# A change to a kernel

A Trainium2 kernel in Tile for eight cores. Each change is traced through the code before it is run; then its result is given, and at the end why.

## The inputs

From the reference program:

~~~python
D_MODEL = 1024
BATCH = 1
SEQ = 1024
DEPTH = 1
MIX_WIDTH = D_MODEL
POOL_WIDTH = D_MODEL // 4
POOL_WINDOWS = (2, 4, 8, 16)
POOL_GROUP = POOL_WIDTH // len(POOL_WINDOWS)
HEAD_DIM = 64
ATTN_WIDTH = MIX_WIDTH - POOL_WIDTH
N_HEADS = ATTN_WIDTH // HEAD_DIM
DILATED_CONFIGS = ((128, 1), (512, 4), (2048, 16))
BLOCK = 128
ROPE_THETA = 10000.0
IN_WIDTH = POOL_WIDTH + 3 * ATTN_WIDTH
_FF_RAW = -(-8 * D_MODEL // 3)
D_FF = ((_FF_RAW + 255) // 256) * 256
EPS = 1e-6
kernel_name = "hybrid_pool_dilated_attn_block"
_drawn_inputs = setup_float32
def setup_float32(seed: int = 0) -> dict:
    key = jax.random.key(0)
    ks = jax.random.split(key, 13)
    f32 = jnp.float32
    nrm = lambda k, shape, s: jax.random.normal(k, shape, f32) * s
    return {
        "x": jax.random.normal(ks[0], (BATCH, SEQ, D_MODEL), f32),
        "ln_pre_mix": 1.0 + nrm(ks[1], (DEPTH, D_MODEL), 0.05),
        "w_in": nrm(ks[2], (DEPTH, D_MODEL, IN_WIDTH), D_MODEL ** -0.5),
        "w_pool": nrm(ks[3], (DEPTH, len(POOL_WINDOWS), POOL_GROUP, POOL_GROUP), POOL_GROUP ** -0.5),
        "pool_scale": 1.0 + nrm(ks[4], (DEPTH, POOL_WIDTH), 0.1),
        "w_out": nrm(ks[5], (DEPTH, MIX_WIDTH, D_MODEL), MIX_WIDTH ** -0.5),
        "ln_post_mix": 1.0 + nrm(ks[6], (DEPTH, D_MODEL), 0.05),
        "ln_pre_ffn": 1.0 + nrm(ks[7], (DEPTH, D_MODEL), 0.05),
        "w_gate": nrm(ks[8], (DEPTH, D_MODEL, D_FF), D_MODEL ** -0.5),
        "w_up": nrm(ks[9], (DEPTH, D_MODEL, D_FF), D_MODEL ** -0.5),
        "w_down": nrm(ks[10], (DEPTH, D_FF, D_MODEL), D_FF ** -0.5),
        "ln_post_ffn": 1.0 + nrm(ks[11], (DEPTH, D_MODEL), 0.05),
    }
def setup_float32(seed=0):
    import zlib
    import numpy as np
    out = dict(_drawn_inputs(seed))
    spreads = {}
    factors = {}
    for name, (base, spread) in spreads.items():
        noise = np.random.default_rng([zlib.crc32(name.encode()), seed]).standard_normal(out[name].shape)
        drawn = base * np.exp(spread * noise) if base else spread * noise
        out[name] = __import__('jax').numpy.asarray(drawn.astype(out[name].dtype))
    for name, factor in factors.items():
        out[name] = (out[name] * factor).astype(out[name].dtype)
    return out
def setup_inputs():
    return {k: jnp.asarray(v).astype(jnp.bfloat16) for k, v in setup_float32(0).items()}
~~~

## The kernel

This version passes the check below.

~~~python
import math
import ml_dtypes
import numpy as np
import concourse.bass as bass
from concourse import mybir
from concourse.replica_groups import get_cc_xor_peer_info
BF = mybir.dt.bfloat16
F32 = mybir.dt.float32
ALU = mybir.AluOpType
ACT = mybir.ActivationFunctionType
NB = ml_dtypes.bfloat16
G8 = [list(range(8))]
NEG = -1.0e30
DFF = 2816
FC = DFF // 8
CT = (128, 128, 96)
PACE = 3
def input_shard_spec():
    a = ("core_a", "core_b", "hbm")
    return {
        "w_gate": (None, None, a),
        "w_up": (None, None, a),
        "w_pool": (None, ("core_a", "core_b"), None, None),
        "pool_scale": (None, ("core_a", "core_b")),
    }
def _count(d):
    c = ((d >= 0) & (d <= 128)).astype(np.int64)
    c += (d >= 0) & (d <= 512) & (d % 4 == 0)
    c += (d >= 0) & (d % 16 == 0)
    return c
def _log_factors():
    l2, l3 = 8 * math.log(2.0), 8 * math.log(3.0)
    best = None
    for i in range(128):
        a = 1.0 + i / 128.0
        b2 = float(np.float32(l2 / a).astype(NB))
        b3 = float(np.float32(l3 / a).astype(NB))
        e = max(abs(a * b2 - l2), abs(a * b3 - l3))
        if best is None or e < best[0]:
            best = (e, a, b2, b3)
    return best[1:]
def _tables():
    a, b2, b3 = _log_factors()
    val = np.array([NEG, 0.0, b2, b3])
    hard = np.array([NEG, 0.0, 0.0, 0.0])
    p = np.arange(128)
    eye = np.eye(128)
    common = {}
    common["ident"] = eye
    t64 = p % 64
    common["pair"] = (t64[:, None] == t64[None, :]) / 1024.0
    common["aid"] = a * eye
    common["nid"] = -eye
    common["pair4"] = (p[:, None] % 32 == p[None, :] % 32) / 1024.0
    m = np.arange(512)
    common["lba"] = val[_count(m[None, :] - p[:, None])]
    common["mba"] = hard[_count(p[:, None] + 384 - m[None, :])]
    common["mca"] = hard[_count(512 + 4 * (p[:, None] % 32 + 96 - np.arange(224)[None, :]))]
    def far(a):
        cnt = _count(512 + 4 * (a[None, :] - p[:, None]))
        return val[np.where((a[None, :] < 32) & (p[:, None] >= 96), 0, cnt)]
    common["lca"] = far(p)
    pos = np.arange(1024)
    freqs = 10000.0 ** (-np.arange(32) * (2.0 / 64))
    ang = pos[:, None] * freqs[None, :]
    cc = np.concatenate([np.cos(ang), np.cos(ang)], 1).reshape(8, 128, 64).transpose(1, 0, 2).reshape(128, 512)
    ss = np.concatenate([-np.sin(ang), np.sin(ang)], 1).reshape(8, 128, 64).transpose(1, 0, 2).reshape(128, 512)
    common["cc"] = cc
    common["ss"] = ss
    per = []
    for pid in range(8):
        g, b = pid // 2, pid % 2
        fp = np.arange(64)
        tl = 64 * (fp // 32) + 32 * b + fp % 32
        d = {}
        d["sel"] = (p[:, None] == tl[None, :]).astype(float)
        rel = np.arange(4)
        q = (128 * rel[:, None] + tl[None, :]).reshape(-1)
        qq = np.concatenate([256 + tl, 384 + tl])
        u = np.arange(64)
        au = 32 * (u // 16) + 16 * (u % 16 // 8) + 8 * b + u % 8
        win = (2, 4, 8, 16)[g]
        bc = ((p[:, None] <= tl[None, :]) & (p[:, None] > tl[None, :] - win)).astype(float)
        same = (p[:, None] == tl[None, :]).astype(float)
        d["bc0"] = bc / np.minimum(tl + 1, win)[None, :] - same
        d["bc"] = bc / win - same
        d["bp"] = ((p[:, None] - 128) > (tl[None, :] - win)).astype(float) / win
        d["mbb"] = hard[_count(qq[:, None] - m[None, :])]
        d["lbb"] = val[_count(q[None, :] - p[:, None])]
        d["mcb"] = hard[_count(512 + 4 * (au[p % 32][:, None] + 64 - np.arange(192)[None, :]))]
        d["lcb"] = far(au)
        per.append(d)
    def pack(d):
        off, o = {}, 0
        for k, v in d.items():
            off[k] = (o, v.shape[1])
            o += v.shape[1]
        return np.concatenate([v for v in d.values()], 1).astype(np.float32).astype(NB), off
    ca, coff = pack(common)
    pa = [pack(d) for d in per]
    return ca, coff, np.stack([x[0] for x in pa]), pa[0][1]
def kernel(tc, ins, outs):
    nc = tc.nc
    out = outs[0]
    cnp, coff, pnp, poff = _tables()
    ctab = nc.inline_tensor(cnp, name="ctab")
    ptab = nc.inline_tensor(pnp, name="ptab")
    x = ins["x"][0]
    ET = mybir.EngineType
    with (
        tc.manual_schedule(engines={ET.SP, ET.PE}),
        tc.sbuf_pool(name="const", bufs=1) as cp,
        tc.sbuf_pool(name="work", bufs=2) as wp,
        tc.sbuf_pool(name="pp", bufs=4) as ppool,
        tc.psum_pool(name="psw", bufs=5) as psw,
        tc.psum_pool(name="pst", bufs=1) as pst,
        tc.psum_pool(name="psv", bufs=2) as psv,
    ):
        def W(dt=F32, cols=512):
            return psw.tile([128, cols], dt, name="w", tag="w")
        def T(dt=F32, cols=512):
            return pst.tile([128, cols], dt, name="t", tag="t")
        ct = cp.tile([128, cnp.shape[1]], BF, name="ct")
        pt = cp.tile([128, pnp.shape[2]], BF, name="pt")
        def C(k):
            o, n = coff[k]
            return ct[:, o:o + n]
        def P(k):
            o, n = poff[k]
            return pt[:, o:o + n]
        w1 = cp.tile([128, 8, 448], BF, name="w1")
        g1 = cp.tile([128, 8], BF, name="g1")
        xo = cp.tile([128, 2, 512], BF, name="xo")
        gpm = cp.tile([128, 512], BF, name="gpm")
        gpf = cp.tile([128, 512], BF, name="gpf")
        gpf4 = cp.tile([128, 256], BF, name="gpf4")
        x24 = cp.tile([128, 2, 256], F32, name="x24")
        g2 = cp.tile([128, 8], BF, name="g2")
        wpool = cp.tile([64, 64], BF, name="wpool")
        psc = cp.tile([128, 1], BF, name="psc")
        psc32 = cp.tile([128, 1], F32, name="psc32")
        wo = cp.tile([128, 8, 1024], BF, name="wo")
        wgu = cp.tile([128, 8, 2 * FC], BF, name="wgu")
        wd = cp.tile([128, 8, 3, 1024], BF, name="wd")
        xt = cp.tile([128, 4, 1024], BF, name="xt")
        SYNC = mybir.DependencyInfo(mybir.DependencyClass.Sync, mybir.DependencyReason.SCHED_ONLY)
        paced = []
        def load(o, i, pace=PACE):
            d = nc.sync.dma_start(out=o, in_=i)
            if pace and len(paced) >= pace:
                tc.add_manual_dep(d.ins, paced[-pace].ins.name, SYNC, reason="pace")
            paced.append(d)
            return d
        def load_c(k0, k1, **kw):
            a, b = coff[k0][0], coff[k1][0] + coff[k1][1]
            load(ct[:, a:b], ctab[:, a:b], **kw)
        def load_x(t, eng=None):
            if eng is None:
                load(xt[:, t, :], x[128 * t:128 * t + 128, :], pace=False)
            else:
                eng.dma_start(out=xt[:, t, :], in_=x[128 * t:128 * t + 128, :])
        load_c("ident", "pair", pace=False)
        load_x(0, nc.scalar)
        nc.scalar.dma_start(out=g1[:], in_=ins["ln_pre_mix"][0].rearrange("(k p) -> p k", p=128))
        nc.scalar.preload_act_table_set("natural_log_exp_and_others")
        pid = nc.sync.partition_id()
        grp = pid // 2
        def load_p(k0, k1, **kw):
            a, b = poff[k0][0], poff[k1][0] + poff[k1][1]
            load(pt[:, a:b], ptab[bass.ds(pid, 1), :, a:b].rearrange("a p f -> (a p) f"), **kw)
        def load_w(slot, col):
            load(w1[:, :, slot * 64:(slot + 1) * 64],
                 ins["w_in"][0][:, bass.ds(col, 64)].rearrange("(k p) n -> p k n", p=128), pace=False)
        def load_xo(h):
            for n in range(2):
                load(xo[64 * n:64 * n + 64, h, :],
                     x[512 * h:512 * h + 512, n * 512:(n + 1) * 512][bass.ds(pid * 64, 64)], pace=False)
        load_w(0, pid * 64 + 256)
        load_w(1, pid * 64 + 1024)
        load_w(2, grp * 64 + 768)
        load_w(3, grp * 64 + 1536)
        load_x(1)
        load_xo(1)
        load_w(4, pid * 64 + 1792)
        load_w(5, grp * 64 + 2304)
        load_w(6, grp * 64)
        load_c("cc", "ss", pace=False)
        load_x(2)
        load_x(3)
        load_p("sel", "sel", pace=False)
        load_c("aid", "pair4", pace=False)
        load_c("mba", "mba", pace=False)
        load_p("bc0", "bp", pace=False)
        load_p("mbb", "mbb", pace=False)
        nc.scalar.dma_start(out=wpool[:], in_=ins["w_pool"][0, 0])
        nc.scalar.dma_start(out=psc[64:128, :], in_=ins["pool_scale"][0].rearrange("(p o) -> p o", o=1))
        load_c("lba", "lba", pace=False)
        load_p("lbb", "lbb", pace=False)
        load(g2[:], ins["ln_pre_ffn"][0].rearrange("(k p) -> p k", p=128), pace=False)
        load_c("mca", "lca", pace=False)
        load_p("mcb", "lcb", pace=False)
        load_xo(0)
        for n in range(2):
            load(gpm[64 * n:64 * n + 64, :], ins["ln_post_mix"][0:1, n * 512:(n + 1) * 512].broadcast_to([64, 512]))
        wout = ins["w_out"][0]
        for q in range(4):
            load(wo[0:64, 2 * q:2 * q + 2, :], wout[256 + 128 * q:384 + 128 * q, :].rearrange("(k p) n -> p k n", p=64))
        for q in range(2):
            load(wo[64:128, 2 * q:2 * q + 2, :], wout[768 + 128 * q:896 + 128 * q, :].rearrange("(k p) n -> p k n", p=64))
        for q in range(2):
            load(wo[64:128, 4 + 2 * q:6 + 2 * q, :], wout[128 * q:128 + 128 * q, :].rearrange("(k p) n -> p k n", p=64))
        for q in range(2):
            for nm, a, b, o in (("w_gate", 0, FC, 0), ("w_up", 0, FC - 32, FC + 32), ("w_up", FC - 32, FC, FC)):
                load(wgu[:, 4 * q:4 * q + 4, o:o + b - a], ins[nm][0][512 * q:512 * q + 512, a:b].rearrange("(k p) n -> p k n", p=128), pace=2)
        def load_wd(r0, r1, after=None):
            for r in range(r0, r1):
                base = ins["w_down"][0][r * FC:(r + 1) * FC, :]
                for c, m in enumerate(CT):
                    d = load(wd[0:m, r, c, :], base[c * 128:c * 128 + m, :], pace=2 if after is None else 3)
                    if after is not None and r == r0 and c == 0:
                        tc.add_manual_dep(d.ins, after.ins.name, SYNC, reason="load order")
        def load_gpf():
            for n in range(2):
                load(gpf[64 * n:64 * n + 64, :], ins["ln_post_ffn"][0:1, n * 512:(n + 1) * 512].broadcast_to([64, 512]))
            for n in range(4):
                load(gpf4[32 * n:32 * n + 32, :], ins["ln_post_ffn"][0:1, n * 256:(n + 1) * 256].broadcast_to([32, 256]))
        load_wd(0, 3)
        gm05 = cp.tile([128, 64], F32, name="gm05")
        nc.gpsimd.memset(gm05[:], -0.5)
        pairf = cp.tile([128, 128], F32, name="pairf")
        idf = cp.tile([128, 64], F32, name="idf")
        idp = cp.tile([128, 128], F32, name="idp")
        pair4f = cp.tile([128, 128], F32, name="pair4f")
        kq = cp.tile([65, 3, 1024], BF, name="kq")
        kqb = cp.tile([65, 512], BF, name="kqb")
        QA, KA, KB = 0, 1, 2
        vv = cp.tile([128, 8, 5, 64], BF, name="vv")
        nc.gpsimd.memset(kq[64:65, KA:KB + 1, :], 1.0)
        nc.gpsimd.memset(vv[:, :, 1, :], 1.0)
        vc = cp.tile([128, 4, 3, 64], BF, name="vc")
        nc.gpsimd.memset(vc[:, :, 1, :], 1.0)
        act = cp.tile([128, 2, 3, 512], BF, name="act")
        nc.gpsimd.memset(act[96:128, :, 2, :], 0.0)
        hT = [[cp.tile([128, 8, 256], BF, name=f"hT{h}{q}") for q in range(2)] for h in range(2)]
        KORD = (0, 1, 4, 5, 2, 3, 6, 7)
        def rpow(src, n=1):
            e = wp.tile([128, n], F32, name="re", tag=f"re{n}", bufs=4)
            r = wp.tile([128, n], F32, name="rr", tag=f"rr{n}", bufs=4)
            with tc.high_priority():
                nc.vector.tensor_scalar(out=e[:], in0=src, scalar1=1e-6, scalar2=None, op0=ALU.add)
                nc.gpsimd.tensor_tensor(out=r[:], in0=e[:], in1=gm05[:, 0:n], op=ALU.pow)
            return r
        sq = []
        def ssq(src):
            junk = wp.tile([128, 1024], BF, name="junkr", tag="junkr", bufs=1)
            s = wp.tile([128, 1], F32, name="rs", tag="rs", bufs=4)
            sq.append(nc.scalar.activation(out=junk[:, 0:src.shape[1]], in_=src, func=ACT.Square, accum_out=s[:]))
            return s
        warm = cp.tile([128, 512], BF, name="warm")
        nc.vector.memset(warm[:], 0.0)
        def warmup(n, ps=None):
            if ps is None:
                ps = W()
            for _ in range(n):
                nc.tensor.matmul(ps[:], warm[:, 0:128], warm[:], start=True, stop=True)
        rtok = cp.tile([128, 8], F32, name="rtok")
        xT = [hT[0][q][:].rearrange("p r f -> p (r f)").rearrange("p (k t) -> p k t", k=4) for q in range(2)]
        def hslice(h, k):
            return hT[h][k % 4 // 2][:].rearrange("p r (j n t) -> p r j n t", j=2, n=2)[:, :, k % 2, k // 4, :]
        def tnorm(t):
            s = ssq(xt[:, t, :])
            e = wp.tile([128, 1], F32, name="se", tag="se", bufs=4)
            nc.vector.tensor_scalar(out=e[:], in0=s[:], scalar1=1.0 / 1024.0, scalar2=1e-6, op0=ALU.mult, op1=ALU.add)
            nc.gpsimd.tensor_tensor(out=rtok[:, t:t + 1], in0=e[:], in1=gm05[:, 0:1], op=ALU.pow)
        def xpose(t):
            ps = W(BF, 1024)
            for k in range(8):
                nc.tensor.transpose(ps[:, k * 128:(k + 1) * 128], xt[:, t, k * 128:(k + 1) * 128], C("ident"))
            i = t % 4
            for q in range(2):
                nc.vector.tensor_mul(
                    out=xT[q][:, :, 128 * i:128 * i + 128],
                    in0=ps[:, 512 * q:512 * q + 512].rearrange("p (k t) -> p k t", k=4),
                    in1=g1[:, 4 * q:4 * q + 4].unsqueeze(2).broadcast_to([128, 4, 128]))
        qks = {}
        def pmm(ps, t, c0, c1):
            h, i = t // 4, t % 4
            for k in range(8) if h == 0 else KORD:
                f = dict(start=(k == 0), stop=(k == 7))
                if h == 0:
                    nc.tensor.matmul(ps[:, 0:c1 - c0], xT[k // 4][:, k % 4, 128 * i:128 * i + 128], w1[:, k, c0:c1], **f)
                else:
                    for r in range(2):
                        nc.tensor.matmul(ps[64 * r:64 * r + 64, 0:c1 - c0], hslice(1, k)[:, 2 * i + r, :], w1[:, k, c0:c1], **f)
        def pscale(t):
            return rtok[:, t:t + 1] if t < 4 else 1.0
        def projq(t):
            ps = W()
            pmm(ps, t, 0, 256)
            pr = wp.tile([128, 256], BF, name="pr", tag="pr")
            nc.scalar.activation(out=pr[:], in_=ps[:, 0:256], func=ACT.Copy, scale=pscale(t))
            t1 = wp.tile([128, 4, 64], BF, name="t1", tag="t1")
            t2 = wp.tile([128, 4, 64], BF, name="t2", tag="t2")
            qk = wp.tile([128, 4, 64], BF, name="qk", tag="qk", bufs=3)
            pr4 = pr[:].rearrange("p (h d) -> p h d", h=4)
            ccb = C("cc")[:, t * 64:(t + 1) * 64].unsqueeze(1).broadcast_to([128, 4, 64])
            nc.gpsimd.tensor_mul(out=t1[:], in0=pr4, in1=ccb)
            for hf in range(2):
                ssb = C("ss")[:, t * 64 + 32 * hf:t * 64 + 32 * hf + 32].unsqueeze(1).broadcast_to([128, 4, 32])
                nc.vector.tensor_mul(out=t2[:, :, 32 * hf:32 * hf + 32], in0=pr4[:, :, 32 - 32 * hf:64 - 32 * hf], in1=ssb)
            nc.vector.tensor_add(out=qk[:], in0=t1[:], in1=t2[:])
            qks[t] = qk
        def projv(t):
            ps = W()
            pmm(ps, t, 256, 448)
            nc.scalar.activation(out=vv[:, t, 0:5:2, :], in_=ps[:, 0:192].rearrange("p (a b) -> p a b", a=3),
                                 func=ACT.Copy, scale=pscale(t))
        pre = {}
        def pre1():
            ps = T()
            nc.tensor.matmul(ps[:, 0:1], pairf[:], pre["s"][:], start=True, stop=True)
            r = rpow(ps[:, 0:1])
            hb = wp.tile([128, 512], BF, name="xg", tag="xg")
            nc.vector.tensor_scalar(out=hb[:], in0=xo[:, 1, :], scalar1=r[:], scalar2=None, op0=ALU.mult)
            pre["hb"] = hb
        def pre2():
            ps = W(BF, 1024)
            for j in range(4):
                nc.tensor.transpose(ps[:, j * 128:(j + 1) * 128], pre["hb"][:, j * 128:(j + 1) * 128], C("ident"))
            for q in range(2):
                nc.vector.tensor_mul(
                    out=h2s[1][q][:].rearrange("p (j n t) -> p j n t", j=2, n=2),
                    in0=ps[:, 256 * q:256 * q + 256].rearrange("p (j n t) -> p j n t", j=2, n=2),
                    in1=g1[:].rearrange("p (n j) -> p j n", n=2)[:, 2 * q:2 * q + 2].unsqueeze(3).broadcast_to([128, 2, 2, 64]))
        def proj(t):
            projq(t)
            projv(t)
        def flip(t):
            qk = qks.pop(t)
            pq = W()
            for i, (hh, rhs, n) in enumerate(((0, C("ident"), 128), (1, C("ident"), 128), (3, C("ident"), 128), (2, P("sel"), 64))):
                nc.tensor.matmul(pq[0:64, i * 128:i * 128 + n], qk[:, hh, :], rhs, start=True, stop=True)
            nc.scalar.copy(out=kq[0:64, :, t * 128:(t + 1) * 128], in_=pq[0:64, 0:384].rearrange("p (a b) -> p a b", a=3))
            nc.scalar.copy(out=kqb[0:64, t * 64:(t + 1) * 64], in_=pq[0:64, 384:448])
        mxh = cp.tile([128, 16], BF, name="mxh")
        nats = {}
        def natmm(key, lhsT, kslot, k0, n):
            ps = W()
            nc.tensor.matmul(ps[:, 0:n], lhsT, kq[0:64, kslot, k0:k0 + n], start=True, stop=True)
            nats[key] = ps
        def nattr(key, bias, n, col):
            ps = nats.pop(key)
            jk = wp.tile([128, 512], BF, name="jk", tag="jk", bufs=1)
            nc.vector.tensor_tensor_reduce(
                out=jk[:, 0:n], in0=ps[:, 0:n], in1=bias, scale=1.0,
                scalar=accs.pop(key, NEG), op0=ALU.add, op1=ALU.max, accum_out=mxh[:, col:col + 1])
        def byclass(ap):
            return ap.rearrange("p (a c) -> p c a", c=4)
        def maxfar(lhsT, kslot, bias, acc):
            ps = W()
            for c in range(4):
                nc.tensor.matmul(ps[32 * c:32 * c + 32, 0:128], byclass(lhsT)[:, c], byclass(kq[0:64, kslot, 0:512])[:, c],
                                 start=True, stop=True, tile_position=(0, 32 * c))
            jk = wp.tile([128, 512], BF, name="jk", tag="jk", bufs=1)
            nc.vector.tensor_tensor_reduce(
                out=jk[:, 0:128], in0=ps[:, 0:128], in1=bias, scale=1.0,
                scalar=NEG, op0=ALU.add, op1=ALU.max, accum_out=acc)
        accs = {}
        farmax = cp.tile([128, 6], F32, name="farmax")
        farnat = cp.tile([128, 6], F32, name="farnat")
        SLOT = {("A", 4): 0, ("A", 5): 1, ("B", 2): 2, ("A", 6): 3, ("A", 7): 4, ("B", 3): 5}
        def fA(i):
            j = SLOT["A", i]
            maxfar(kq[0:64, QA, i * 128:(i + 1) * 128], KA, C("mca")[:, 96 - 32 * (i - 4):224 - 32 * (i - 4)], farmax[:, j:j + 1])
        def fB(u):
            j = SLOT["B", u]
            maxfar(kqb[0:64, u * 128:(u + 1) * 128], KB, P("mcb")[:, 64 - 64 * (u - 2):192 - 64 * (u - 2)], farmax[:, j:j + 1])
        def unclass(*keys):
            js = [SLOT[k] for k in keys]
            a, b = js[0], js[-1] + 1
            ps = T()
            nc.tensor.matmul(ps[:, 0:b - a], idp[:], farmax[:, a:b], start=True, stop=True)
            with tc.high_priority():
                nc.vector.tensor_copy(out=farnat[:, a:b], in_=ps[:, 0:b - a])
            for k, j in zip(keys, js):
                accs[k] = farnat[:, j:j + 1]
        def rangeA(i):
            k0 = 384 if i == 4 else 512 * (i // 4)
            return k0, 128 * (i + 1) - k0
        def rangeB(u):
            k0 = 384 if u == 2 else 512 * (u // 2)
            return k0, 256 * (u + 1) - k0
        def nA(i):
            k0, n = rangeA(i)
            natmm(("A", i), kq[0:64, QA, i * 128:(i + 1) * 128], KA, k0, n)
        def nB(u):
            k0, n = rangeB(u)
            natmm(("B", u), kqb[0:64, u * 128:(u + 1) * 128], KB, k0, n)
        def tA(i):
            n = rangeA(i)[1]
            nattr(("A", i), C("mba")[:, 512 - n:512], n, i)
        def tB(u):
            n = rangeB(u)[1]
            nattr(("B", u), P("mbb")[:, 512 - n:512], n, 8 + u)
        def mA(i):
            nA(i)
            tA(i)
        def mB(u):
            nB(u)
            tB(u)
        def vperm():
            ps = W()
            for c in range(4):
                for t in range(4):
                    nc.tensor.matmul(ps[32 * t:32 * t + 32, 128 * c:128 * c + 128], byclass(C("ident"))[:, c], vv[:, t, 0:3:2, :],
                                     start=True, stop=True, tile_position=(0, 32 * t))
            nc.scalar.copy(out=vc[:, :, 0:3:2, :], in_=ps[:].rearrange("p (c a d) -> p c a d", c=4, a=2))
        def rows(h):
            row = W()
            for i in range(4):
                nc.tensor.matmul(row[64:65, i * 128:(i + 1) * 128], mxh[:, 4 * h + i:4 * h + i + 1], C("nid"), start=True, stop=True)
            nc.scalar.copy(out=kq[64:65, QA, 512 * h:512 * h + 512], in_=row[64:65, :])
            row = W()
            for u in range(2):
                nc.tensor.matmul(row[64:65, u * 128:(u + 1) * 128], mxh[:, 8 + 2 * h + u:9 + 2 * h + u], C("nid"), start=True, stop=True)
            nc.vector.tensor_copy(out=kqb[64:65, 256 * h:256 * h + 256], in_=row[64:65, 0:256])
        class Attn:
            def __init__(self, h, send):
                self.h, self.send = h, send
                self.nj = 4 * h + 4
                self.oa = psv.tile([128, 512], F32, name="oa", tag="v")
                self.ob = psv.tile([128, 512], F32, name="ob", tag="v")
                self.p = {}
            def sfar(self):
                sa, sb = W(), W()
                nc.tensor.matmul(sa[:], C("aid"), C("lca").unsqueeze(1).broadcast_to([128, 4, 128]), start=True, stop=False)
                for c in range(4):
                    nc.tensor.matmul(sa[:, 128 * c:128 * c + 128], byclass(kq[:, KA, 0:512])[:, c], byclass(kq[:, QA, 512:1024])[:, c], start=False, stop=(c == 3))
                nc.tensor.matmul(sb[:, 0:256], C("aid"), P("lcb").unsqueeze(1).broadcast_to([128, 4, 64]), start=True, stop=False)
                for c in range(4):
                    nc.tensor.matmul(sb[:, 64 * c:64 * c + 64], byclass(kq[:, KB, 0:512])[:, c], byclass(kqb[:, 256:512])[:, c], start=False, stop=(c == 3))
                pa = ppool.tile([128, 768], BF, name="pa", tag="pa")
                nc.scalar.activation(out=pa[:, 0:512], in_=sa[:], func=ACT.Exp, scale=0.125)
                nc.scalar.activation(out=pa[:, 512:768], in_=sb[:, 0:256], func=ACT.Exp, scale=0.125)
                self.p["far"] = pa
            def vfar(self):
                pa = self.p.pop("far")
                for c in range(4):
                    nc.tensor.matmul(byclass(self.oa[:])[:, c], vc[:, c, 0:2, :], pa[:, 128 * c:128 * c + 128], start=(c == 0), stop=False)
                for c in range(4):
                    nc.tensor.matmul(byclass(self.ob[:, 0:256])[:, c], vc[:, c, 1:3, :], pa[:, 512 + 64 * c:576 + 64 * c], start=(c == 0), stop=False)
            def s(self, j):
                h = self.h
                lo = 128 * max(0, j - 4 * h)
                hi = 128 if j < 4 * h else 512
                na, m0 = hi - lo, max(0, 512 * h - 128 * j)
                nb, lb, mb0 = na // 2, lo // 2, m0 // 2
                one = na + nb <= 512
                sa = W()
                sb = sa[:, na:na + nb] if one else W()[:, 0:nb]
                nc.tensor.matmul(sa[:, 0:na], C("aid"), C("lba")[:, m0:m0 + na], start=True, stop=False)
                nc.tensor.matmul(sa[:, 0:na], kq[:, KA, j * 128:(j + 1) * 128], kq[:, QA, 512 * h + lo:512 * h + hi], start=False, stop=True)
                nc.tensor.matmul(sb, C("aid"), P("lbb")[:, mb0:mb0 + nb], start=True, stop=False)
                nc.tensor.matmul(sb, kq[:, KB, j * 128:(j + 1) * 128], kqb[:, 256 * h + lb:256 * h + lb + nb], start=False, stop=True)
                pa = ppool.tile([128, 768], BF, name="pa", tag="pa")
                nc.scalar.activation(out=pa[:, 0:na + nb if one else na], in_=sa[:, 0:na + nb if one else na], func=ACT.Exp, scale=0.125)
                if not one:
                    nc.scalar.activation(out=pa[:, na:na + nb], in_=sb, func=ACT.Exp, scale=0.125)
                self.p[j] = (pa, lo, na)
            def v(self, j):
                pa, lo, na = self.p.pop(j)
                a, b = j == 0, j == self.nj - 1
                nb, lb = na // 2, lo // 2
                nc.tensor.matmul(self.oa[:, lo:lo + na], vv[:, j, 0:2, :], pa[:, 0:na], start=a, stop=b)
                nc.tensor.matmul(self.ob[:, lb:lb + nb], vv[:, j, 1:3, :], pa[:, na:na + nb], start=a, stop=b)
            def fin(self):
                sA, sB, _ = self.send
                oa, ob = self.oa, self.ob
                rd = wp.tile([128, 512], F32, name="rd", tag="rd")
                with tc.high_priority():
                    nc.scalar.activation(out=rd[64:128, :], in_=oa[64:128, :], func=ACT.Ln)
                    first = nc.scalar.activation(out=rd[64:128, :], in_=rd[64:128, :], func=ACT.Exp, scale=-1.0)
                    nc.vector.tensor_mul(out=sA[0:64].rearrange("p s t -> p (s t)"), in0=oa[0:64, :], in1=rd[64:128, :])
                second = nc.scalar.activation(out=rd[0:64, 0:256], in_=ob[0:64, 0:256], func=ACT.Ln)
                tc.add_manual_dep(second.ins, first.ins.name, NOSYNC, reason="engine order")
                nc.scalar.activation(out=rd[0:64, 0:256], in_=rd[0:64, 0:256], func=ACT.Exp, scale=-1.0)
                nc.vector.tensor_mul(out=sB[64:128].rearrange("p s t -> p (s t)"), in0=ob[64:128, 0:256], in1=rd[0:64, 0:256])
        pool_d = {}
        def pool_a(h):
            ps = W()
            for i in range(4):
                t = 4 * h + i
                nc.tensor.matmul(ps[0:64, i * 64:(i + 1) * 64], vv[:, t, 4, :], P("bc0") if t == 0 else P("bc"), start=True, stop=(t == 0))
                if t > 0:
                    nc.tensor.matmul(ps[0:64, i * 64:(i + 1) * 64], vv[:, t - 1, 4, :], P("bp"), start=False, stop=True)
            dt = wp.tile([64, 256], BF, name="dt", tag="dt")
            nc.scalar.copy(out=dt[:], in_=ps[0:64, 0:256])
            pool_d[h] = dt
        def pool_b(h):
            py = W()
            nc.tensor.matmul(py[64:128, 0:256], wpool[:], pool_d[h][:], start=True, stop=True)
            nc.scalar.activation(out=sends[h][2][64:128].rearrange("p s t -> p (s t)"), in_=py[64:128, 0:256],
                                 func=ACT.Copy, scale=psc32[64:128, :])
        sends = [(cp.tile([128, 8, 64], BF, name=f"sA{h}"), cp.tile([128, 8, 32], BF, name=f"sB{h}"),
                  cp.tile([128, 8, 32], BF, name=f"sC{h}")) for h in range(2)]
        LA = [cp.tile([128, 8, 64], BF, name=f"LA{h}") for h in range(2)]
        x2s = [cp.tile([128, 512], F32, name=f"x2{h}") for h in range(2)]
        h2s = [[cp.tile([128, 256], BF, name=f"h2{h}{q}") for q in range(2)] for h in range(2)]
        rc2 = [cp.tile([128, 8, 3, 64], BF, name=f"rc2{h}") for h in range(2)]
        yos = [cp.tile([128, 512], BF, name=f"yo{h}") for h in range(2)]
        NOSYNC = mybir.DependencyInfo(mybir.DependencyClass.NoSync, mybir.DependencyReason.DATA)
        sent = []
        def send(cc, *args, **kw):
            inc = cc.remote_dma_broadcast_einops(*args, **kw)
            t = cc.last_trigger
            if sent:
                tc.add_manual_dep(t.ins, sent[-1].ins.name, NOSYNC, reason="send order")
            sent.append(t)
            return inc
        def exch1(h):
            sA, sB, sC = sends[h]
            L = LA[h]
            lv = L[64:128].rearrange("p (x g) (m f) -> p x (g m) f", x=2, m=2)
            with tc.collective(replica_groups=G8, shared_outs=[L[:]], sems=1, stream="mix") as cc:
                inc = send(cc, lv[:, 1], sC[64:128], remote_sem=cc.sems[0], rearrange="R p S f -> S p R f")
                inc += send(cc, L[0:64], sA[0:64], remote_sem=cc.sems[0], rearrange="R p S f -> S p R f")
                inc += send(cc, lv[:, 0], sB[64:128], remote_sem=cc.sems[0], rearrange="R p S f -> S p R f")
                cc.wait_inc(cc.sems[0], inc, acquire=[L[:]])
        class Post:
            def __init__(self, h):
                self.h = h
            def mm(self, k0=0, k1=8):
                L = LA[self.h]
                if k0 == 0:
                    self.ps = psv.tile([128, 512], F32, name="pm", tag="v")
                ps = self.ps
                for k in range(k0, k1):
                    for n in range(2):
                        nc.tensor.matmul(ps[64 * n:64 * n + 64, :], L[:, k, :], wo[:, k, n * 512:(n + 1) * 512], start=(k == 0), stop=(k == 7))
                if k1 < 8:
                    return
                with tc.high_priority():
                    self.s = ssq(ps[:])
                self.gp = wp.tile([128, 512], F32, name="gp", tag="gp")
                nc.vector.tensor_mul(out=self.gp[:], in0=ps[:], in1=gpm[:])
            def n1(self):
                ps = T()
                nc.tensor.matmul(ps[:, 0:1], pairf[:], self.s[:], start=True, stop=True)
                r = rpow(ps[:, 0:1])
                x2 = x2s[self.h]
                with tc.high_priority():
                  nc.vector.scalar_tensor_tensor(out=x2[:], in0=self.gp[:], scalar=r[:], in1=xo[:, self.h, :], op0=ALU.mult, op1=ALU.add)
                with tc.high_priority():
                    self.s2 = ssq(x2[:])
                if self.h == 1:
                    order["act"] = sq[-1]
                self.xb = wp.tile([128, 512], BF, name="xb", tag="xg")
                with tc.high_priority():
                    nc.gpsimd.tensor_copy(out=self.xb[:], in_=x2[:])
            def n2(self):
                ps = T()
                nc.tensor.matmul(ps[:, 0:1], pairf[:], self.s2[:], start=True, stop=True)
                r2 = rpow(ps[:, 0:1])
                self.dg = wp.tile([128, 128], BF, name="dg", tag="dg")
                with tc.high_priority():
                    nc.vector.tensor_scalar(out=self.dg[:], in0=C("ident"), scalar1=r2[:], scalar2=None, op0=ALU.mult)
            def n3(self):
                pt2 = W()
                for j in range(4):
                    nc.tensor.matmul(pt2[:, j * 128:(j + 1) * 128], self.xb[:, j * 128:(j + 1) * 128], self.dg[:], start=True, stop=True)
                with tc.high_priority():
                    for q in range(2):
                        self.last = nc.vector.tensor_mul(
                            out=h2s[self.h][q][:].rearrange("p (j n t) -> p j n t", j=2, n=2),
                            in0=pt2[:, 256 * q:256 * q + 256].rearrange("p (j n t) -> p j n t", j=2, n=2),
                            in1=g2[:].rearrange("p (n j) -> p j n", n=2)[:, 2 * q:2 * q + 2].unsqueeze(3).broadcast_to([128, 2, 2, 64]))
                if self.h == 1:
                    order["dve"] = self.last
        def exch2(h):
            with tc.collective(replica_groups=G8, shared_outs=[hT[h][0][:], hT[h][1][:]], sems=2, stream="ag") as cc:
                for q in range(2):
                    inc = send(cc, hT[h][q][:], h2s[h][q][:], remote_sem=cc.sems[q], repeat="R p f -> S p R f")
                    cc.wait_inc(cc.sems[q], inc, acquire=[hT[h][q][:]])
        order = {}
        def ordered(eng, d):
            if eng in order:
                tc.add_manual_dep(d.ins, order.pop(eng).ins.name, NOSYNC, reason="engine order")
        class FF:
            def __init__(self, h):
                self.h = h
                self.steps = self.run()
            def go(self, n=999):
                for _ in range(n):
                    if next(self.steps, None) is None:
                        return
            def run(self):
                h, open_ = self.h, {}
                for kind, c, k0, k1 in (("g", 0, 0, 4), ("u", 0, 0, 4), ("g", 0, 4, 8), ("u", 0, 4, 8), ("g", 1, 0, 8), ("u", 1, 0, 8), ("g", 2, 0, 8), ("u", 2, 0, 8)):
                    m = CT[c]
                    if k0 == 0:
                        open_[kind] = W()
                    ps = open_[kind]
                    o = 128 * c if kind == "g" else FC + 32 + 128 * c
                    for k in KORD[k0:k1]:
                        f = dict(start=(k == 0), stop=(k == 7))
                        if kind == "u" and c == 2:
                            for r in range(2):
                                nc.tensor.matmul(ps[64 * r:64 * r + 64, 0:256], wgu[:, k, 2 * FC - 64:2 * FC], hslice(h, k)[:, 4 * r:4 * r + 4, :], **f)
                        else:
                            nc.tensor.matmul(ps[:], wgu[:, k, o:o + 128], hslice(h, k), **f)
                        if k == 7:
                            if kind == "g":
                                sg = wp.tile([128, 512], BF, name="sg", tag="sg")
                                ordered("act", nc.scalar.activation(out=sg[0:m, :], in_=ps[0:m, :], func=ACT.Silu))
                                if c == 2:
                                    nc.vector.tensor_mul(out=act[64:96, h, c, :], in0=ps[96:128, :], in1=sg[64:96, :])
                            elif c < 2:
                                ordered("dve", nc.vector.tensor_mul(out=act[:, h, c, :], in0=ps[:], in1=sg[:]))
                            else:
                                for r in range(2):
                                    nc.vector.tensor_mul(out=act[0:64, h, c, 256 * r:256 * r + 256], in0=ps[64 * r:64 * r + 64, 0:256], in1=sg[0:64, 256 * r:256 * r + 256])
                        yield 1
        def exch3(h):
            with tc.collective(replica_groups=G8, shared_outs=[rc2[h][:]], sems=1, stream="act") as cc:
                inc = send(cc,
                    rc2[h][:], act[:, h].rearrange("p c (s t) -> p c s t", t=64), remote_sem=cc.sems[0], rearrange="R p c S t -> S p R c t")
                cc.wait_inc(cc.sems[0], inc, acquire=[rc2[h][:]])
        class Down:
            def __init__(self, h):
                self.h = h
            def mm(self, r0=0, r1=8):
                h = self.h
                if r0 == 0:
                    self.ps = W()
                ps = self.ps
                for r in range(r0, r1):
                    for c, m in enumerate(CT):
                        for n in range(2):
                            nc.tensor.matmul(ps[64 * n:64 * n + 64, :], rc2[h][0:m, r, c, :], wd[0:m, r, c, n * 512:(n + 1) * 512],
                                             start=(r == 0 and c == 0), stop=(r == 7 and c == 2))
                if r1 < 8:
                    return
                self.s = ssq(ps[:])
                self.gp = wp.tile([128, 512], F32, name="gp", tag="gp")
                nc.vector.tensor_mul(out=self.gp[:], in0=ps[:], in1=gpf[:])
            def n1(self):
                ps = T()
                nc.tensor.matmul(ps[:, 0:1], pairf[:], self.s[:], start=True, stop=True)
                r = rpow(ps[:, 0:1])
                nc.vector.scalar_tensor_tensor(out=yos[self.h][:], in0=self.gp[:], scalar=r[:], in1=x2s[self.h][:], op0=ALU.mult, op1=ALU.add)
        def exch4(h):
            gat = hT[h]
            allgather(gat[:], yos[h][:])
            ov = out[0, 512 * h:512 * h + 512, :].rearrange("(r t) (n f) -> t r n f", t=64, n=2)
            for n in range(2):
                nc.sync.dma_start(out=ov[:, :, n, :], in_=gat[64 * n:64 * n + 64])
        def spread():
            for sc in range(2):
                for n in range(4):
                    p0 = 64 * (n // 2) + 32 * sc
                    nc.sync.dma_start(out=x24[32 * n:32 * n + 32, sc, :], in_=x2s[1][p0:p0 + 32, 256 * (n % 2):256 * (n % 2) + 256])
        class Tail:
            def __init__(self, sc):
                self.sc = sc
            def mm(self, r0=0, r1=8):
                sc = self.sc
                if r0 == 0:
                    self.ps = W()
                ps = self.ps
                for r in range(r0, r1):
                    for c, m in enumerate(CT):
                        for n in range(4):
                            nc.tensor.matmul(ps[32 * n:32 * n + 32, 0:256], rc2[1][0:m, r, c, 32 * sc:32 * sc + 32], wd[0:m, r, c, n * 256:(n + 1) * 256],
                                             start=(r == 0 and c == 0), stop=(r == 7 and c == 2), tile_position=(0, 32 * n))
                if r1 < 8:
                    return
                self.s = ssq(ps[:, 0:256])
                self.gp = wp.tile([128, 512], F32, name="gp", tag="gp")
                nc.vector.tensor_mul(out=self.gp[:, 0:256], in0=ps[:, 0:256], in1=gpf4[:])
            def n1(self):
                sc = self.sc
                ps = T()
                nc.tensor.matmul(ps[:, 0:1], pair4f[:], self.s[:], start=True, stop=True)
                r = rpow(ps[:, 0:1])
                nc.vector.scalar_tensor_tensor(out=yos[1][:, 256 * sc:256 * sc + 256], in0=self.gp[:, 0:256], scalar=r[:], in1=x24[:, sc, :], op0=ALU.mult, op1=ALU.add)
        gats = [xt[:].rearrange("p a b -> p (a b)").rearrange("p (r f) -> p r f", r=8), hT[1][0][:], hT[1][1][:]]
        def last_send(cc, i):
            dst, src = gats[i], (yos[0][:] if i == 0 else yos[1][:, 256 * i - 256:256 * i])
            for arm in tc.SwitchCoreId([ET.Pool]):
                base, rank = arm.logical - arm.logical % 8, arm.logical % 8
                to = get_cc_xor_peer_info(arm.logical, rank, node_id_4=arm.node_id_4)
                cc.remote_dma(dst[:, rank, :], src, remote_sem=cc.sems[i], pid=to.peer_pid,
                              routing_id=to.peer_routing_id, dma_engine_mask=to.peer_dma_mask)
                if rank == 0:
                    inc = sum(bin(get_cc_xor_peer_info(base + r, r, node_id_4=arm.node_id_4).peer_dma_mask).count("1") for r in range(8))
                    cc.wait_inc(cc.sems[i], inc, acquire=[dst])
            return i, 0, dst
        def last_store(cc, sent):
            i, inc, dst = sent
            if i == 0:
                ov = out[0, 0:512, :].rearrange("(r t) (n f) -> t r n f", t=64, n=2)
                for n in range(2):
                    for q in range(2):
                        nc.sync.dma_start(out=ov[:, 4 * q:4 * q + 4, n, :], in_=dst[64 * n:64 * n + 64, 4 * q:4 * q + 4])
            else:
                ov = out[0, 512:1024, :].rearrange("(r u t) (n f) -> u n t r f", u=2, t=32, n=4)
                for n in range(4):
                    (nc.sync if n % 2 == 0 or i == 1 else nc.scalar).dma_start(out=ov[i - 1, n], in_=dst[32 * n:32 * n + 32])
        warmup(7)
        xpose(0)
        tnorm(0)
        nc.vector.tensor_copy(out=pairf[:], in_=C("pair"))
        nc.vector.tensor_copy(out=idf[:], in_=C("ident")[:, 0:64])
        warmup(5)
        projq(0)
        xpose(1)
        tnorm(1)
        pre["s"] = ssq(xo[:, 1, :])
        projq(1)
        pre1()
        projv(0)
        projv(1)
        pre2()
        exch2(1)
        xpose(2)
        nc.vector.tensor_copy(out=pair4f[:], in_=C("pair4"))
        nc.gpsimd.tensor_copy(out=idp[:].rearrange("p (a c) -> p a c", c=4), in_=C("ident").rearrange("p (c a) -> p a c", c=4))
        flip(0)
        tnorm(2)
        xpose(3)
        proj(2)
        flip(1)
        tnorm(3)
        mA(0)
        proj(3)
        nc.vector.tensor_copy(out=psc32[64:128, :], in_=psc[64:128, :])
        flip(2)
        mA(1)
        mB(0)
        flip(3)
        mA(2)
        mA(3)
        mB(1)
        projq(4)
        pool_a(0)
        projv(4)
        rows(0)
        pool_b(0)
        projq(5)
        a0 = Attn(0, sends[0])
        a0.s(0)
        a0.s(1)
        flip(4)
        a0.s(2)
        a0.v(0)
        a0.s(3)
        a0.v(1)
        flip(5)
        projv(5)
        fA(4)
        a0.v(2)
        a0.v(3)
        a0.fin()
        exch1(0)
        projq(6)
        fA(5)
        projq(7)
        unclass(("A", 4))
        mA(4)
        fB(2)
        projv(6)
        spare = psv.tile([128, 512], F32, name="oa", tag="v")
        flip(6)
        warmup(2, spare)
        unclass(("A", 5), ("B", 2))
        mA(5)
        vperm()
        flip(7)
        mB(2)
        fA(6)
        p0, p1 = Post(0), Post(1)
        p0.mm(0, 2)
        fA(7)
        fB(3)
        warmup(1, spare)
        unclass(("A", 6))
        mA(6)
        p0.mm(2, 4)
        unclass(("A", 7), ("B", 3))
        nA(7)
        nB(3)
        tA(7)
        tB(3)
        p0.mm(4, 8)
        projv(7)
        rows(1)
        p0.n1()
        pool_a(1)
        a1 = Attn(1, sends[1])
        a1.sfar()
        a1.s(3)
        a1.s(4)
        p0.n2()
        a1.vfar()
        a1.s(5)
        p0.n3()
        exch2(0)
        a1.v(3)
        a1.v(4)
        pool_b(1)
        load_wd(3, 8, p0.last)
        load_gpf()
        for j in range(6, 8):
            a1.s(j)
            a1.v(j - 1)
        a1.v(7)
        a1.fin()
        exch1(1)
        f0, f1 = FF(0), FF(1)
        f0.go(15)
        p1.mm()
        f0.go(3)
        p1.n1()
        f0.go(11)
        p1.n2()
        f0.go(5)
        p1.n3()
        exch2(1)
        f0.go()
        exch3(0)
        f1.go()
        exch3(1)
        spread()
        d0 = Down(0)
        t0, t1_ = Tail(0), Tail(1)
        with tc.collective(replica_groups=G8, shared_outs=gats, sems=3) as cc:
            d0.mm()
            t0.mm(0, 2)
            d0.n1()
            sent0 = last_send(cc, 0)
            t0.mm(2, 8)
            t1_.mm(0, 3)
            last_store(cc, sent0)
            t0.n1()
            sent1 = last_send(cc, 1)
            t1_.mm(3, 8)
            t1_.n1()
            last_store(cc, sent1)
            sent2 = last_send(cc, 2)
            last_store(cc, sent2)
~~~

## The check

Each version is built for the chip and then run in the instruction-level simulator with its race detector on. The run must end, and the outputs must be finite and agree with the reference within bounds. A version can fail by a data race, a semaphore race, a deadlock, NaN or inf, wrong values, a read of memory that it has not written, or a refusal by the build. The simulator fills memory that was never written with NaN and refuses most reads of bytes that still belong to an earlier tile. Tile gives a tile its slot at its first write; tiles of one tag take their slots in the order in which the code first writes them, while other ready work may be reordered; a deadlock over slots is found when the kernel is built.

## Change 1, to the kernel above

~~~diff
--- before.py
+++ after.py
@@ -136,6 +136,7 @@
         gpf4 = cp.tile([128, 256], BF, name="gpf4")
         x24 = cp.tile([128, 2, 256], F32, name="x24")
         g2 = cp.tile([128, 8], BF, name="g2")
+        grow = cp.tile([16, 128], BF, name="grow")
         wpool = cp.tile([64, 64], BF, name="wpool")
         psc = cp.tile([128, 1], BF, name="psc")
         psc32 = cp.tile([128, 1], F32, name="psc32")
@@ -161,7 +162,10 @@
                 eng.dma_start(out=xt[:, t, :], in_=x[128 * t:128 * t + 128, :])
         load_c("ident", "pair", pace=False)
         load_x(0, nc.scalar)
-        nc.scalar.dma_start(out=g1[:], in_=ins["ln_pre_mix"][0].rearrange("(k p) -> p k", p=128))
+        nc.scalar.dma_start(out=grow[0:8, :], in_=ins["ln_pre_mix"][0].rearrange("(k p) -> k p", p=128))
+        load_x(1, nc.scalar)
+        load_x(2, nc.scalar)
+        nc.scalar.dma_start(out=grow[8:16, :], in_=ins["ln_pre_ffn"][0].rearrange("(k p) -> k p", p=128))
         nc.scalar.preload_act_table_set("natural_log_exp_and_others")
         pid = nc.sync.partition_id()
         grp = pid // 2
@@ -179,13 +183,11 @@
         load_w(1, pid * 64 + 1024)
         load_w(2, grp * 64 + 768)
         load_w(3, grp * 64 + 1536)
-        load_x(1)
         load_xo(1)
         load_w(4, pid * 64 + 1792)
         load_w(5, grp * 64 + 2304)
         load_w(6, grp * 64)
         load_c("cc", "ss", pace=False)
-        load_x(2)
         load_x(3)
         load_p("sel", "sel", pace=False)
         load_c("aid", "pair4", pace=False)
@@ -196,7 +198,6 @@
         nc.scalar.dma_start(out=psc[64:128, :], in_=ins["pool_scale"][0].rearrange("(p o) -> p o", o=1))
         load_c("lba", "lba", pace=False)
         load_p("lbb", "lbb", pace=False)
-        load(g2[:], ins["ln_pre_ffn"][0].rearrange("(k p) -> p k", p=128), pace=False)
         load_c("mca", "lca", pace=False)
         load_p("mcb", "lcb", pace=False)
         load_xo(0)
@@ -267,11 +268,20 @@
         xT = [hT[0][q][:].rearrange("p r f -> p (r f)").rearrange("p (k t) -> p k t", k=4) for q in range(2)]
         def hslice(h, k):
             return hT[h][k % 4 // 2][:].rearrange("p r (j n t) -> p r j n t", j=2, n=2)[:, :, k % 2, k // 4, :]
+        def gcol(i, g):
+            ps = T(BF, 1024)
+            nc.tensor.transpose(ps[:, 0:8], grow[0:8, :], C("ident")[0:8, 0:8]) if i == 0 else nc.tensor.transpose(ps[:, 0:16], grow[:], C("ident")[0:16, 0:16])
+            nc.vector.tensor_copy(out=g[:], in_=ps[:, 8 * i:8 * i + 8])
+        def after_send(d):
+            if sent:
+                tc.add_manual_dep(d.ins, sent[-1].ins.name, NOSYNC, reason="engine order")
         def tnorm(t):
             s = ssq(xt[:, t, :])
             e = wp.tile([128, 1], F32, name="se", tag="se", bufs=4)
             nc.vector.tensor_scalar(out=e[:], in0=s[:], scalar1=1.0 / 1024.0, scalar2=1e-6, op0=ALU.mult, op1=ALU.add)
-            nc.gpsimd.tensor_tensor(out=rtok[:, t:t + 1], in0=e[:], in1=gm05[:, 0:1], op=ALU.pow)
+            d = nc.gpsimd.tensor_tensor(out=rtok[:, t:t + 1], in0=e[:], in1=gm05[:, 0:1], op=ALU.pow)
+            if t == 3:
+                after_send(d)
         def xpose(t):
             ps = W(BF, 1024)
             for k in range(8):
@@ -304,7 +314,9 @@
             qk = wp.tile([128, 4, 64], BF, name="qk", tag="qk", bufs=3)
             pr4 = pr[:].rearrange("p (h d) -> p h d", h=4)
             ccb = C("cc")[:, t * 64:(t + 1) * 64].unsqueeze(1).broadcast_to([128, 4, 64])
-            nc.gpsimd.tensor_mul(out=t1[:], in0=pr4, in1=ccb)
+            d = nc.gpsimd.tensor_mul(out=t1[:], in0=pr4, in1=ccb)
+            if t == 3:
+                after_send(d)
             for hf in range(2):
                 ssb = C("ss")[:, t * 64 + 32 * hf:t * 64 + 32 * hf + 32].unsqueeze(1).broadcast_to([128, 4, 32])
                 nc.vector.tensor_mul(out=t2[:, :, 32 * hf:32 * hf + 32], in0=pr4[:, :, 32 - 32 * hf:64 - 32 * hf], in1=ssb)
@@ -706,44 +718,47 @@
                 ov = out[0, 512:1024, :].rearrange("(r u t) (n f) -> u n t r f", u=2, t=32, n=4)
                 for n in range(4):
                     (nc.sync if n % 2 == 0 or i == 1 else nc.scalar).dma_start(out=ov[i - 1, n], in_=dst[32 * n:32 * n + 32])
-        warmup(7)
+        warmup(6)
         xpose(0)
+        gcol(0, g1)
         tnorm(0)
         nc.vector.tensor_copy(out=pairf[:], in_=C("pair"))
         nc.vector.tensor_copy(out=idf[:], in_=C("ident")[:, 0:64])
-        warmup(5)
-        projq(0)
         xpose(1)
         tnorm(1)
+        xpose(2)
+        gcol(1, g2)
+        tnorm(2)
+        warmup(6)
+        projq(0)
+        projq(1)
         pre["s"] = ssq(xo[:, 1, :])
-        projq(1)
+        projq(2)
         pre1()
         projv(0)
         projv(1)
+        projv(2)
         pre2()
         exch2(1)
-        xpose(2)
         nc.vector.tensor_copy(out=pair4f[:], in_=C("pair4"))
         nc.gpsimd.tensor_copy(out=idp[:].rearrange("p (a c) -> p a c", c=4), in_=C("ident").rearrange("p (c a) -> p a c", c=4))
         flip(0)
-        tnorm(2)
         xpose(3)
-        proj(2)
+        tnorm(3)
         flip(1)
-        tnorm(3)
         mA(0)
+        flip(2)
         proj(3)
         nc.vector.tensor_copy(out=psc32[64:128, :], in_=psc[64:128, :])
-        flip(2)
         mA(1)
         mB(0)
+        mA(2)
         flip(3)
-        mA(2)
+        projq(4)
         mA(3)
         mB(1)
-        projq(4)
+        projv(4)
         pool_a(0)
-        projv(4)
         rows(0)
         pool_b(0)
         projq(5)
~~~

### Trace

1. The hunks, in diff order.
   - A new const tile `grow`, [16, 128] BF, 256 bytes per partition.
   - The scalar-queue DMA into `g1` is replaced by one into `grow[0:8, :]`. `load_x(1)` and `load_x(2)` join that queue, and a second DMA fills `grow[8:16, :]`.
   - `load_x(1)` and `load_x(2)` leave the sync queue.
   - The sync load of `g2` is removed.
   - New helper `gcol`: a PE transpose into a `T` tile (tag `t`, one slot), then a vector copy into `g`. New helper `after_send`: a NoSync edge from the last send trigger.
   - `tnorm(3)` and the `t1` multiply of `projq(3)` get that edge.
   - The top-level order changes: `gcol(0, g1)` after `xpose(0)`, `gcol(1, g2)` after `xpose(2)`, and projections, flips and maxima of tokens 0 to 4 are moved.

2. The `grow` loads. `ins["ln_pre_mix"][0].rearrange("(k p) -> k p", p=128)` turns 1024 elements into [8, 128], which matches `grow[0:8, :]`. The other fills rows 8 to 15. The innermost runs are contiguous and the shapes agree. Together they cover all 16 rows that `grow[:]` reads in `gcol(1, g2)`.

3. The `x` loads. `xt[:, 1, :]` and `xt[:, 2, :]` are still written, through `eng.dma_start`, before the `xpose` and `tnorm` calls that read them. Each row of `xt` has one writer at this stage, and the tile's dependencies come from its access history, so changing the queue loses no wait. The moved loads used `pace=False`, so no pacing edge went with them.

4. The removed `g2` load was also unpaced, but it stood in `paced`. The first paced load is `gpm`, at `paced[-3]`. At that point the last entries are the two DMAs of `load_xo(0)` and, before them, `load_p("mcb", "lcb")`. None of those three is the `g2` load, so the edge of `gpm` is unchanged, and the two moved edges only point to earlier loads. The new writer of `g2` is `gcol(1, g2)`; its reader is `Post.n3`, issued far later.

5. Legality of `gcol`. With `i == 0`, `grow[0:8, :]` is 8 partitions by 128 columns, the identity is `C("ident")[0:8, 0:8]`, and the output is `ps[:, 0:8]`, 128 by 8, in BF. With `i == 1` the sizes are 16 and `ps[:, 0:16]`. The Trainium skill states that a PE transpose of 2-byte elements writes pairs as 4-byte words, each at its own address for unit step and even runs. Runs of 8 and 16 starting at column 0 are even and aligned. The copy reads `ps[:, 0:8]` or `ps[:, 8:16]` on the vector engine, which may read PSUM. A `T(BF, 1024)` tile is 2 KiB, one bank, the same as the float form.

6. Who writes `g1` before its first read? The old writer, the scalar DMA `out=g1[:]`, is gone. Going through the printed code for the name, the reads are in `xpose` (`in1=g1[:, 4 * q:4 * q + 4]...`) and `pre2`. The only remaining write is `nc.vector.tensor_copy(out=g[:], in_=ps[:, 8 * i:8 * i + 8])`, reached with `g = g1` from `gcol(0, g1)`.

7. The position of that call. The new sequence is `warmup(6)`, `xpose(0)`, `gcol(0, g1)`, `tnorm(0)`. Running `xpose(0)` by hand: eight transposes fill `ps` columns 0 to 1023; then for q = 0 a vector multiply reads `g1[:, 0:4]` into `xT[0][:, :, 0:128]`, and for q = 1 one reads `g1[:, 4:8]` into `xT[1][:, :, 0:128]`. Both are traced before `gcol` runs at all. Could the scheduler still place the copy first? Tile builds dependencies in the order in which the code issues instructions. The multiplies come first, so against the copy they form a write-after-read: the copy waits for the multiplies, never the reverse. Does anything else fill `g1`? It is a fresh tile of `cp` with `bufs=1`, and no memset touches it.

8. Consequence. On every schedule the two multiplies of `xpose(0)` take gamma from a tile that has had no write. A tile gets its slot at its first write, so at that read `g1` holds no written bytes. `xpose(1)`, `xpose(2)` and `pre2` come after `gcol(0, g1)` and are sound; the first token tile alone is spoiled. If the bytes were read as the simulator fills them, they would be NaN and would go through `pmm(ps, 0, 0, 256)` into the projections, but the unwritten read is the earlier event.

9. The `after_send` edges. `exch2(1)` precedes `tnorm(3)` and `proj(3)`, so `sent[-1]` is its second trigger. That trigger waits on `h2s[1]`, written by `pre2`, which depends on `xo`, `pairf` and `g1`, not on token tile 3. No cycle arises.

10. Slots of tag `qk`, `bufs=3`. `projq(0)`, `projq(1)`, `projq(2)` take three. `projq(3)` needs the first back, and `flip(0)` stands before `proj(3)` on PE. `projq(4)` needs the second, and `flip(1)` stands earlier. `projq(5)` needs the third, and `flip(2)` also stands earlier. The rotation completes.

11. Reordered reads. `mA(2)` now precedes `flip(3)`; `rangeA(2)` is keys 0 to 383, covering token tiles 0 to 2, all flipped by then. `mA(3)` and `mB(1)` (keys 0 to 511) still follow `flip(3)`. `pool_a(0)` follows `projv(3)`. `flip(1)` uses `P("sel")`, loaded earlier. These hold.

12. Weighing. The loads, transposes, edges and slot rotations stand. The call order `xpose(0)` before `gcol(0, g1)` leaves the first gamma read without a writer, on every schedule. The forecast is a failure by reading never-written memory; a refusal at the build or NaN would be other faces of the same fault.

Verdict before the run: it reads memory that it has not written, or goes out of bounds (chance of passing: 3 in 100).

### Result

The version read memory that it had not written, or went out of bounds.

~~~text
concourse.bass_interp.WorkerFailure: Worker process crashed during simulation: 1 (exit code 1), 2 (exit code 1), 3 (exit code 1), 4 (exit code 1), 5 (exit code 1), 6 (exit code 1), 7 (exit code 1), 8 (exit code 1)
Worker 1 raised RuntimeError: Attempt to read data for sbuf tensor g1_117 (id: 9) accessed memory that's uninitialized
(The other workers' errors are in this exception's `raised`, and on stderr.)
~~~

## Trying a fix

Steps 6 to 8 found it: the uninitialized SBUF tensor `g1_117` is the tile `g1`, which `xpose(0)` multiplies by before `gcol(0, g1)` writes it. The repair must put that writer ahead of `xpose(0)`. `gcol(1, g2)` already precedes every reader of `g2`.

~~~diff
--- before.py
+++ after.py
@@ -720,6 +720,6 @@
                     (nc.sync if n % 2 == 0 or i == 1 else nc.scalar).dma_start(out=ov[i - 1, n], in_=dst[32 * n:32 * n + 32])
         warmup(6)
+        gcol(0, g1)
         xpose(0)
-        gcol(0, g1)
         tnorm(0)
         nc.vector.tensor_copy(out=pairf[:], in_=C("pair"))
~~~

All eight columns of `g1` are written by the vector copy before either multiply of `xpose(0)` is issued, so both multiplies wait for it. The transpose needs only `grow[0:8, :]` and `C("ident")`, whose loads are issued earlier, and the single `t` slot is free. No count or space changes. The remaining risk is a fault that the early stop hid in the reordered projections, flips or `after_send` edges; their rotations hold on recount. Chance of passing: 91 in 100.

The patched version passed the check.

The run confirms that writing `g1` before `xpose(0)` cures the fault in the simulator; the patched version was not run on a chip. The new loads, `after_send` edges and reordering stay, though no run tested them alone. Given up: the eight transposes of `xpose(0)` now stand behind the gamma transpose in the hand-ordered PE stream. Placing `gcol(0, g1)` between those transposes and the multiplies would avoid that: the writer has to stand ahead of the multiplies, not, as was said before the run, ahead of the whole of `xpose(0)`.

## Why change 1 failed

The rule comes from the language: dependencies follow the order in which instructions are traced, so a write traced after a read is held behind it and cannot supply it. Before the change, the scalar DMA into the gamma tile, traced ahead of `xpose(0)`, protected the same lines.

A chip would be harmed too (not run): the multiplies would scale token tile 0 by whatever bytes the SBUF held, and nothing later rewrites that part of `xT` before `pmm` uses it.

The trace in hindsight. The forecast was right. Steps 6 and 7 decided it, and they hold.

The patched version keeps the loads, the edges and the later reordering, so its run found no fault, in the simulator, in the parts that steps 2 to 5 and 9 to 11 examined. It did not test any of them alone.

To carry over. When a tile's writer is replaced or moved, check that the new write is traced before the first instruction that reads those bytes, since a write traced later is ordered behind that read.
